# A change to a kernel

A Trainium2 kernel in Tile. Each change is traced through the code before it is run; then its result is given, and at the end why.

## The inputs

From the reference program:

~~~python
D_MODEL = 2048
BATCH = 1
SEQ = 256
DEPTH = 2
N_MIXERS = 2
N_S5 = (DEPTH + 1) // 2
N_CONV = DEPTH // 2
S5_GROUP = 16
S5_GROUPS = D_MODEL // S5_GROUP
S5_STATE = 64
S5_CHUNK = 128
DT_MIN = 1e-3
DT_MAX = 1e-1
CONV_WIDTH = 31
D_FF = ((8 * D_MODEL + 3 * 256 - 1) // (3 * 256)) * 256
ALPHA = (2 * DEPTH) ** 0.25
BETA = (8 * DEPTH) ** -0.25
LN_EPS = 1e-5
N_MOD = 6
kernel_name = 'hybrid_s5_conformer_conv_deepnorm_adaln'
_drawn_inputs = setup_inputs
def setup_inputs(seed: int = 0) -> dict:
    key = jax.random.key(seed)
    ks = jax.random.split(key, 24)
    f32 = jnp.float32
    D, G, P, I, F, W = D_MODEL, S5_GROUPS, S5_STATE, S5_GROUP, D_FF, CONV_WIDTH
    nrm = lambda k, shape, s: jax.random.normal(k, shape, f32) * s
    n_idx = jnp.arange(P, dtype=f32)
    return {
        'x': nrm(ks[0], (BATCH, SEQ, D), 1.0),
        'c': nrm(ks[1], (BATCH, D), 1.0),
        'ada_w': nrm(ks[2], (DEPTH, D, N_MOD * D), 0.1 * D ** -0.5),
        'ada_b': nrm(ks[3], (DEPTH, N_MOD * D), 0.01),
        'ln_g': 1.0 + nrm(ks[4], (DEPTH, 2, D), 0.01),
        'ln_b': nrm(ks[5], (DEPTH, 2, D), 0.01),
        's5_lam_re': -0.5 + nrm(ks[6], (N_S5, G, P), 0.01),
        's5_lam_im': math.pi * n_idx + nrm(ks[7], (N_S5, G, P), 0.01),
        's5_log_dt': jax.random.uniform(ks[8], (N_S5, G), f32, math.log(DT_MIN), math.log(DT_MAX)),
        's5_b_re': nrm(ks[9], (N_S5, G, P, I), (2 * I) ** -0.5),
        's5_b_im': nrm(ks[10], (N_S5, G, P, I), (2 * I) ** -0.5),
        's5_c_re': nrm(ks[11], (N_S5, G, I, P), (2 * P) ** -0.5),
        's5_c_im': nrm(ks[12], (N_S5, G, I, P), (2 * P) ** -0.5),
        's5_d': nrm(ks[13], (N_S5, D), 1.0),
        's5_w_glu': nrm(ks[14], (N_S5, D, 2 * D), BETA * D ** -0.5),
        'cv_w_pw1': nrm(ks[15], (N_CONV, D, 2 * D), D ** -0.5),
        'cv_w_dw': nrm(ks[16], (N_CONV, W, D), W ** -0.5),
        'cv_b_dw': nrm(ks[17], (N_CONV, D), 0.01),
        'cv_norm_g': 1.0 + nrm(ks[18], (N_CONV, D), 0.01),
        'cv_norm_b': nrm(ks[19], (N_CONV, D), 0.01),
        'cv_w_pw2': nrm(ks[20], (N_CONV, D, D), BETA * D ** -0.5),
        'ffn_w_gu': nrm(ks[21], (DEPTH, D, 2 * F), D ** -0.5),
        'ffn_w_down': nrm(ks[22], (DEPTH, F, D), BETA * F ** -0.5),
    }
def setup_inputs(seed=0):
    import zlib
    import numpy as np
    out = dict(_drawn_inputs(seed))
    spreads = {}
    factors = {'ada_b': 6.92,
     'ln_g': 2.769,
     'ln_b': 2.701,
     's5_lam_re': 64.0,
     's5_lam_im': 64.0,
     's5_log_dt': 64.0,
     's5_b_re': 64.0,
     's5_b_im': 64.0,
     's5_c_re': 64.0,
     's5_c_im': 64.0,
     'cv_b_dw': 8.0,
     'cv_norm_g': 64.0,
     'cv_norm_b': 64.0}
    for name, (base, spread) in spreads.items():
        noise = np.random.default_rng([zlib.crc32(name.encode()), seed]).standard_normal(out[name].shape)
        drawn = base * np.exp(spread * noise) if base else spread * noise
        out[name] = __import__('jax').numpy.asarray(drawn.astype(out[name].dtype))
    for name, factor in factors.items():
        out[name] = (out[name] * factor).astype(out[name].dtype)
    return out
~~~

## The kernel

This version passes the check below. Parts that the changes do not touch are left out, as marked.

~~~python
import math
from contextlib import ExitStack
import numpy as np
import concourse.bass as bass
import concourse.tile as tile
from concourse import mybir
from concourse.masks import make_identity
from concourse._compat import with_exitstack
F32 = mybir.dt.float32
F32R = mybir.dt.float32r
I32 = mybir.dt.int32
AF = mybir.ActivationFunctionType
ALU = mybir.AluOpType
ADD, SUB, MUL = ALU.add, ALU.subtract, ALU.mult
PSUM = bass.MemoryType.PSUM
P = 128
D = 2048
NCH = D // P
SEQ = 256
# ... lines 20 to 22 left out
CONV_G = 8
# ... lines 24 to 26 left out
EW = SEQ + 2
NS = 64
GI = 16
NPAIR = 64
# ... lines 31 to 34 left out
def _pi_pieces(bits, count):
    rest, pieces = math.pi / 2, []
    for _ in range(count):
# ... lines 38 to 40 left out
        pieces.append(p)
# ... lines 42 to 44 left out
class Ops:
    def __init__(self, nc, eng, pool, name="ops"):
        self.nc, self.e, self.pool, self.n, self.name = nc, eng, pool, 0, name
# ... lines 48 to 50 left out
        return self.pool.tile(list(shape), dtype, tag=self.name + tag if tag else name, name=name, bufs=bufs or 1)
    def ts(self, out, a, s1, op0, s2=None, op1=None):
        if op1 is None:
            self.e.tensor_scalar(out=out, in0=a, scalar1=s1, scalar2=None, op0=op0)
        else:
            self.e.tensor_scalar(out=out, in0=a, scalar1=s1, scalar2=s2, op0=op0, op1=op1)
# ... lines 57 to 63 stand in the diff
        u = self.tmp(k.shape, I32, tag="exp8")
        self.ts(u, t.bitcast(I32), 23, ALU.logical_shift_left)
        return u.bitcast(F32)
    def exp(self, out, x):
        sh = x.shape
# ... lines 69 to 71 left out
        self.ts(kf, kf, MAGIC, SUB)
        self.stt(r, kf, -0.693359375, xc, MUL, ADD)
        self.stt(r, kf, 2.12194440e-4, r, MUL, ADD)
        self.tt(z, r, r, MUL)
        self.ts(p, r, 1.9875691500e-4, MUL)
        for c in (1.3981999507e-3, 8.3334519073e-3, 4.1665795894e-2, 1.6666665459e-1):
            self.stt(p, p, c, r, ADD, MUL)
        self.stt(p, p, 5.0000001201e-1, z, ADD, MUL)
# ... lines 80 to 82 left out
        self.ts(k1, k1, MAGIC, SUB)
# ... lines 84 to 86 left out
    def sincos(self, s_out, c_out, x):
        sh = x.shape
        m, kf, r, z, sp, cp = (self.tmp(sh) for _ in range(6))
# ... lines 90 to 126 left out
class S5:
    def __init__(self, tc, const, ident, psum, psum_tag, psum2):
        self.psum2 = psum2
        self.tc, self.nc, self.ident = tc, tc.nc, ident
        self.psum, self.ptag = psum, psum_tag
        self.keep_ctx, self.work_ctx, self.mats_ctx = ExitStack(), ExitStack(), ExitStack()
        self.keep = self.keep_ctx.enter_context(tc.tile_pool(name="s5keep", bufs=1))
        self.cm = self.keep.tile([P, 4, NPAIR, GI], F32, name="cm")
        self.sel = self.keep.tile([P, 4, 2, 32], F32, name="sel")
        for q in range(4):
            p = 2 * (q % 2) + q // 2
            self.nc.vector.tensor_copy(out=self.sel[:, q], in_=bc(ident[:, 32 * p:32 * p + 32], 1, 2))
        self.fold = self.keep.tile([P, 32], F32, name="fold")
        for q in range(1, 4):
            self.nc.gpsimd.tensor_tensor(
                out=self.fold, in0=ident[:, 0:32] if q == 1 else self.fold, in1=ident[:, 32 * q:32 * q + 32], op=ADD)
        self.ap = const.tile([P, 2, NPAIR], F32, name="ap")
        self.qm, self.tq = {}, {}
        w = self.mats_ctx.enter_context(tc.tile_pool(name="s5mats", bufs=1, side="right"))
        self.mb = [w.tile([P, 2, 4, 2, 2, GI], F32, name=f"mb{i}") for i in range(2)]
        self.mc = [w.tile([P, 6, 4, 2, GI], F32, name=f"mc{i}") for i in range(2)]
        self.lz = [w.tile([P, 2, 2, P], F32, name=f"lz{i}") for i in range(2)]
        self.bd = [w.tile([P, P], F32, name=f"bd{i}") for i in range(2)]
        self.dd = [w.tile([P, P], F32, name=f"dd{i}") for i in range(2)]
        self.rh = [w.tile([P, 4, 2, HALF], F32, name=f"rho{i}") for i in range(2)]
        for i in range(2):
            for m in (self.mb, self.mc, self.bd, self.rh):
                self.nc.gpsimd.memset(m[i], 0.0)
# ... lines 155 to 201 left out
    def prep(self, pp):
# ... lines 203 to 219 left out
        wt = keep.tile([P, 8, 2, NPAIR], F32, name="wt")
        self.wt, self.half = wt[:, 1:], wt[:, 0]
# ... lines 222 to 252 left out
    def matrices(self, q, engines):
        nc, keep = self.nc, self.keep
        sl = slice(16 * q, 16 * q + 16)
        _, cfr, cfi, ar, ai = (bc(self.par[:, i, sl], 2, GI) for i in range(5))
# ... lines 257 to 284 left out
    def double(self, t, w, j, xt, yt, npair, v):
        n = 1 << j
        src = t[:, :, :, 0:n]
        if n == 1:
            src, xs, ys = t[:, :, :, 0], xt[:, :, :, 0], yt[:, :, :, 0]
            f = [bc(w[:, r, :], 1, 2) for r in range(2)]
        else:
            xs, ys = xt[:, :, :, 0:n], yt[:, :, :, 0:n]
# ... lines 293 to 296 left out
        for out, a, b, op in parts:
            last = v.tensor_tensor(out=out, in0=a, in1=b, op=op)
        return last
    def tables(self, ct, behind=()):
# ... lines 301 to 303 left out
        lo = 4 * (ct % 4)
        order = ExitStack()
# ... lines 306 to 313 left out
        order = ExitStack()
# ... lines 315 to 334 left out
        nc.scalar.copy(out=self.lz[ct % 2].rearrange("p h r b -> p (h r b)"), in_=bb)
# ... lines 336 to 349 left out
        for r_, end in ((0, False), (1, True)):
# ... lines 351 to 413 left out
):
    nc = tc.nc
    const = ctx.enter_context(tc.tile_pool(name="const", bufs=1))
    rawp = ctx.enter_context(tc.tile_pool(name="raw", bufs=4))
# ... lines 418 to 446 left out
    s5 = S5(tc, const, ident, auxp, "aux", pin_ctx.enter_context(tc.tile_pool(name="pin", bufs=2, space=PSUM)))
# ... lines 448 to 455 left out
    X = const.tile([P, NCH, SEQ], F32, name="X")
    c_rep = const.tile([P, NCH, 32], F32, name="c_rep")
    mod1 = const.tile([P, 6, NCH], F32, name="mod1")
    h_all = const.tile([P, 2 * NCH * EW], F32R, name="h")
    c_act = const.tile([P, NCH], F32, name="c_act")
    nc.scalar.activation(out=c_act, in_=c_col, func=AF.Sigmoid)
    nc.vector.tensor_tensor(out=c_act, in0=c_act, in1=c_col, op=MUL)
    nc.vector.tensor_copy(out=c_rep, in_=bc(c_act, 2, 32))
    mod = [const.tile([P, 6, NCH], F32, name="mod0"), mod1]
# ... lines 465 to 472 stand in the diff
            eng.dma_start(r[:, :kn, at:at + n], src[k0 * P:(k0 + kn) * P, c0:c0 + n].rearrange("(k p) n -> p k n", p=P))
            at += n
        return r
    class Later:
        def __init__(self):
            self.now, self.todo = 0, []
        def put(self, units, fn):
            self.todo.append((self.now + units, fn))
        def tick(self):
# ... lines 482 to 484 left out
            for _, fn in due:
# ... lines 486 to 489 left out
    later, turning = Later(), Later()
    def queue_behind(instructions):
        st = ExitStack()
        for i in instructions:
            st.enter_context(tc.issue_after(i.ins))
# ... lines 495 to 505 stand in the diff
            if kk == NCH - 1:
                part = tp.tile([P, 528], F32, tag="adas", name="adas", bufs=1)[:, :512][:, :n]
                nc.scalar.copy(out=part, in_=acc)
            yield
        nb, ch = n // P, c0 // P
        tr = aux("adat")
        for b in range(nb):
            nc.tensor.transpose(tr[:, b * P:(b + 1) * P], part[:, b * P:(b + 1) * P], ident)
        sums = tr[:, 1:1 + nb]
        with queue_behind([s5.ready]):
            nc.vector.tensor_reduce(
                out=sums, in_=tr[:, :n].rearrange("p (b q r) -> p b q r", q=4, r=32)[:, :, :, 0], axis=mybir.AxisListType.X, op=ADD)
        nc.vector.scalar_tensor_tensor(
            out=mod[layer][:, j, ch:ch + nb], in0=sums, scalar=plus_one(j), in1=ab_col[layer][:, 16 * j + ch:16 * j + ch + nb], op0=ADD, op1=ADD)
    class AdaQueue:
        def __init__(self, parts):
            self.todo = [(l, j, b, k) for l, j, b in parts for k in range(NCH if b == 0 else NCH // 2)]
            self.credit = 0.0
            self.rate = 0.0
            self.hold = False
            self.due, self.behind = [], False
        def run(self, marks=()):
# ... lines 528 to 541 left out
        def step(self):
            if not self.todo:
                return lambda: None
            layer, j, b0, k = self.todo.pop(0)
            nb = 4 - b0
            rows, n = 4 // nb, 512 * nb
            r = rawp.tile([P, 4, 512], F32, tag="raw", name="rawa").rearrange("p a b -> p (a b)").rearrange("p (k n) -> p k n", n=n)
# ... lines 549 to 551 left out
        def add(self, layer, j, b0, k, r):
            nb = 4 - b0
            rows, n = 4 // nb, 512 * nb
            if k == 0:
                self.acc = sp_ada.tile([P, D], F32, tag="adaacc", name="adaacc")
            acc = self.acc[:, :n]
            for i in range(rows):
                kk = rows * k + i
                if kk == 0:
                    nc.vector.tensor_scalar(out=acc, in0=r[:, 0], scalar1=c_act[:, 0:1], scalar2=None, op0=MUL)
                else:
                    nc.vector.scalar_tensor_tensor(out=acc, in0=r[:, i], scalar=c_act[:, kk:kk + 1], in1=acc, op0=MUL, op1=ADD)
            if kk < NCH - 1:
                return
            h = 32 * nb
            def total():
                ps = auxp.tile([P, 512], F32, tag="ada", name="adar", bufs=1)
                for b in range(nb):
                    nc.tensor.matmul(ps[32 * b:32 * b + 32, :], ones[:, 0:32], acc[:, 512 * b:512 * b + 512], start=True, stop=True)
                part = tp.tile([P, 528], F32, tag="adas", name="adas", bufs=1)[:, :512]
                nc.scalar.copy(out=part[:h], in_=ps[:h])
                later.put(1, lambda: turned(part))
            def turned(part):
                tr = aux("adat")
                for b in range(4):
                    nc.tensor.transpose(tr[:, b * h:(b + 1) * h], part[:h, b * P:(b + 1) * P], ident[:h, :h])
                nc.vector.scalar_tensor_tensor(
                    out=mod[layer][:, j, 4 * b0:].rearrange("p (b c) -> p c b", c=4),
                    in0=tr[:, :4 * h].rearrange("p (c b r) -> p c b r", b=nb, r=32)[:, :, :, 0],
                    scalar=plus_one(j), in1=ab_col[layer][:, 16 * j + 4 * b0:16 * j + 16].rearrange("p (b c) -> p c b", c=4),
                    op0=ADD, op1=ADD)
            later.put(1, total)
    def inverse_std(v, y, hv, t):
# ... lines 585 to 588 left out
        v.stt(y, t, 1.5849, y, SUB, MUL)
        c = 1.5 ** 0.2
        v.tt(t, y, y, MUL)
        v.tt(t, t, hv, MUL)
        v.stt(hv, t, 5.0 * c ** 2 / 3.0, t, SUB, MUL)
# ... lines 594 to 600 stand in the diff
            for k in range(2):
                nc.tensor.matmul(b[:, :SEQ], ones_m, z[:, k], start=k == 0, stop=k == 1)
            self.shift = self.sp.tile([P, SEQ], F32, tag="lnshift", name="shift", bufs=1)
            nc.scalar.copy(out=self.shift, in_=b[:, :SEQ])
            self.move(z)
        def move(self, z):
            nc.vector.tensor_tensor(out=z, in0=z, in1=bc(self.shift, 1, z.shape[1]), op=SUB)
        def add(self, i, z):
            sq = self.sp.tile([P, 2, SEQ], F32, tag="lnsq", name="lnsq", bufs=2)
            if i == 7 and self.halves:
                self.tail = z, sq
                self.marks = [nc.scalar.activation(out=sq[:, k], in_=z[:, k], func=AF.Square) for k in range(2)]
                return
            nc.scalar.activation(out=sq, in_=z, func=AF.Square)
            s = self.s
            if i == 0:
                self.first = (z, sq)
                return
            a, b = self.first or (s[:, 0], s[:, 1])
            self.first = None
            nc.vector.tensor_tensor(out=s[:, 0], in0=a, in1=z, op=ADD)
            if i == 6 and self.halves:
                self.behind = [lambda: nc.vector.tensor_tensor(out=s[:, 1], in0=b, in1=sq, op=ADD),
                               lambda: nc.vector.tensor_tensor(out=s[:, :, 0], in0=s[:, :, 0], in1=s[:, :, 1], op=ADD)]
            elif i < 7:
                nc.vector.tensor_tensor(out=s[:, 1], in0=b, in1=sq, op=ADD)
            else:
                self.tail = [(64, sq[:, 0]), (64, sq[:, 1])]
# ... lines 629 to 633 left out
        def finish(self, fill=None):
            sp, s = self.sp, self.s
            b = aux("lnsum")
            for k in range(2):
                for q in range(4):
                    t = slice(64 * q, 64 * q + 64)
                    nc.tensor.matmul(b[32 * q:32 * q + 32, 0:P], ones[:, 0:32], s[:, :, k, t], start=k == 0, stop=False)
            for n, (o, a) in enumerate(self.tail):
                for q in range(4):
                    t = slice(64 * q, 64 * q + 64)
                    mm = nc.tensor.matmul(b[32 * q:32 * q + 32, o:o + 64], ones[:, 0:32], a[:, t], start=False, stop=n == len(self.tail) - 1)
            if fill:
                with queue_behind([mm]):
                    next(fill)
            t, hv = (sp.tile([P, 64], F32, tag=n, name=n, bufs=1) for n in ("lnt", "lnhv"))
            yr = sp.tile([P, 2, 64], F32, tag="lny", name="lny", bufs=1)
            y = yr[:, 0]
            v = Ops(nc, nc.vector, sp)
# ... lines 652 to 658 stand in the diff
                mm = nc.tensor.matmul(rv[:, :, 64 * q:64 * q + 64], row_of[:, q, :], yr, start=True, stop=True)
            if fill:
                with queue_behind([mm]):
                    next(fill)
            return r
    def normal(z, r):
        n = z.shape[1]
# ... lines 666 to 690 stand in the diff
            if not feed:
                later.tick()
                ada.tick()
# ... lines 694 to 700 stand in the diff
                if u == 0:
                    with queue_behind(w.marks):
                        feed.start()
                    next(feed.fill, None)
                    feed(0)
                later.tick()
                if u + 1 < len(units):
                    feed(u + 1)
            turning.tick()
            last = u == len(units) - 1
            if u in before:
                before[u]()
            for part in [(b,) for b in range(len(acc))] if last and not in_turn else (tuple(range(len(acc))),):
                order = [(w.hi, k, h) for k in range(kn) for h in range(2)] + [(w.lo, k, 0) for k in range(kn)]
                if last and in_turn:
# ... lines 716 to 721 stand in the diff
                    for bank in part:
                        if wide:
                            nc.tensor.matmul(
                                acc[bank].rearrange("p a b -> p (a b)"), x[:, bank * HALF:(bank + 1) * HALF], wt[:, k], start=first, stop=end)
                            continue
                        for i, m in enumerate(banks[bank]):
# ... lines 728 to 734 stand in the diff
        for k in range(2):
            for t in range(2):
                o = k * SEQ + t * HALF
                nc.tensor.transpose(b[:, o:o + HALF], u[t][:, c0 + k * P:c0 + (k + 1) * P], ident)
        then(b.rearrange("p (k n) -> p k n", n=SEQ))
    def split(src, hi, lo):
        a = nc.scalar.copy(out=hi, in_=src)
        return a, nc.vector.tensor_tensor(out=lo, in0=src, in1=hi.bitcast(F32), op=SUB)
    class Feed:
        def __init__(self, stats, make, fill):
            self.stats, self.make, self.fill = stats, make, fill
            self.marks = []
# ... lines 747 to 756 stand in the diff
        hg, hb = const2.tile([P, NCH], F32, name=name + "g"), const2.tile([P, NCH], F32, name=name + "b")
        nc.vector.tensor_tensor(out=hg, in0=g, in1=sc1, op=MUL)
        nc.vector.tensor_tensor(out=hb, in0=b, in1=sc1, op=MUL)
        nc.vector.tensor_tensor(out=hb, in0=hb, in1=sh, op=ADD)
        return hg, hb
    def scaled(name, v, f):
        t = const2.tile([P, NCH], F32, name=name)
        nc.vector.tensor_scalar(out=t, in0=v, scalar1=f, scalar2=None, op0=MUL)
        return t
    def affine(out_, in_, g, b):
        return nc.scalar.activation(out=out_, in_=in_, func=AF.Identity, scale=g, bias=b)
    class Entry:
        def __init__(self, sp, stats, raw, hg, hb, xg, xb):
            self.sp, self.stats, self.hg, self.hb, self.xg, self.xb = sp, stats, hg, hb, xg, xb
            raw = raw.rearrange("p (k a n) -> p k a n", a=2, n=EW)
            self.hi, self.lo = raw[:, :, 0], raw[:, :, 1]
            for j, v in enumerate((hg, hb)):
                nc.scalar.copy(out=self.hi[:, :, SEQ + j], in_=v)
                nc.vector.tensor_tensor(out=self.lo[:, :, SEQ + j], in0=v, in1=self.hi[:, :, SEQ + j].bitcast(F32), op=SUB)
        def split(self, i):
            for ch in (2 * i, 2 * i + 1):
                g, hi = self.hg[:, ch:ch + 1], self.hi[:, ch, 0:SEQ]
# ... lines 779 to 787 left out
        def make(self, u):
            for i in (2 * u, 2 * u + 1):
                s2 = slice(2 * i, 2 * i + 2)
                h = self.sp.tile([P, 2, SEQ], F32, tag="hf", name="hf", bufs=2)
                for k in range(2):
                    ch = 2 * i + k
                    affine(h[:, k], X[:, ch], self.hg[:, ch:ch + 1], self.hb[:, ch:ch + 1])
                last = split(h, hh[:, s2], hl[:, s2])
                later.put(9 + i, lambda i=i: self.back(i))
            return last
        def panel(self, wsrc, segs, ahead, wp, then):
            sp = self.sp
            acc = [accp.tile([P, 2, SEQ], F32, tag="acc", name="acc").rearrange("p a b -> p (a b)") for _ in range(2)]
            acc += [aux("acc"), auxp.tile([P, 512], F32, tag="ada", name="acc", bufs=1)]
            w = ready.pop(0)
            last = []
            for u in range(4):
                coming = Unit(wp, wsrc, 4 * u + 4, 4, segs) if u < 3 else None
                order = [(wt, k, xx) for wt, xx in ((w.hi, self.hi), (w.lo, self.hi), (w.hi, self.lo)) for k in range(4)]
# ... lines 807 to 832 left out
            def final():
                nonlocal last
                with queue_behind(newest.marks):
                    held_back[:] = last = self.make(3)
            def constants():
                held_back.clear()
                cols = sp.tile([P, 4, 2], F32, tag="ecol", name="ecol", bufs=1)
                ts = [sp.tile([P, 2, SEQ], F32, tag="sg", name="sg", bufs=2) for _ in range(2)]
                with queue_behind([*last, *newest.marks]):
# ... lines 842 to 846 left out
                then([(ts[m // 2][:, m % 2], cols[:, m, 1:2], ts[m // 2]) for m in range(4)])
            later.put(4, final)
            turning.put(4, constants)
    def entry_gated(a, b, sp):
        s = sp.tile([P, SEQ], F32, tag="h0", name="h0", bufs=1)
# ... lines 852 to 858 stand in the diff
            if stats and stats.behind:
                with queue_behind([done]):
                    stats.behind.pop(0)()
        if stats is None:
            return
        i, z = ch // 2, X[:, ch:ch + 2]
        if i == 0:
            later.put(1, lambda: stats.begin(z))
            later.put(1, lambda: stats.add(0, z))
            for p in range(1, 8):
# ... lines 869 to 874 stand in the diff
        segs = [(off, 256), (width + off, 256)]
        if entry:
            def from_entry(vs):
                for i in range(2):
                    entry_gated(vs[i], vs[2 + i], sp)
                then(vs[0][2])
            entry.panel(wsrc, segs, [(256, 256), (width + 256, 256)], kw["wp"], from_entry)
            ada.credit = -3.0
            return
        acc = gemm(wsrc, 0, NCH, segs, xh, banks=((0, 2), (1, 3)), wide=wide, **kw)
        t = sp.tile([P, 2, SEQ], F32, tag="sg", name="sg", bufs=2)
        for i, ab in enumerate(acc):
            nc.scalar.activation(out=t[:, i], in_=ab[:, 1], func=AF.Sigmoid)
            nc.vector.tensor_tensor(out=t[:, i], in0=ab[:, 0], in1=t[:, i], op=MUL)
        if wide:
            turning.put(2, lambda: turned([t[:, 0], t[:, 1]], 0, then))
        else:
            then(t)
    def add_later(ys, gt, ch, stats, sp):
        yt = [sp.tile([P, 2, SEQ], F32, tag="sg", name="yt", bufs=2).rearrange("p a b -> p (a b)") for _ in range(2)]
        nc.scalar.copy(out=yt[0], in_=ys[0].rearrange("p a b -> p (a b)"))
# ... lines 896 to 898 left out
    def gu_cols(f):
        return [(f * P, 256), (DFF + f * P, 256)]
    class Output:
        def __init__(self, sp, g):
            self.sp, self.g = sp, g
            self.banks, self.xg = {}, {}
        def start(self):
            raw = rawp.tile([P, 4, 512], F32, tag="raw", name="lng").rearrange("p a b -> p (a b)")[0:3]
# ... lines 907 to 917 left out
        def rows_hi_hi_lo(self, raw):
            gb, lo = self.gr, ident[0:3, 2:3]
            hi = self.sp.tile([3, 1], F32, tag="lom", name="lom", bufs=1)
# ... lines 921 to 926 left out
        def scale(self, i, tag):
# ... lines 928 to 934 left out
                    b = auxp.tile([P, 512], F32, tag="ada", name="out", bufs=1)
# ... lines 936 to 938 left out
                    b = accp.tile([P, 2, SEQ], F32, tag="acc", name="out").rearrange("p a b -> p (a b)")
# ... lines 940 to 948 left out
        def finish(self, stats):
# ... lines 950 to 953 left out
            with tc.manual_schedule(engines={mybir.EngineType.PE}):
                b = accp.tile([P, 2, SEQ], F32, tag="acc", name="lnsum").rearrange("p a b -> p (a b)")
# ... lines 956 to 961 left out
                hi = sp.tile([P, 2], F32R, tag="lnmh", name="lnmh", bufs=1)
# ... lines 963 to 988 left out
            made = None
            for n in (0, 1, 2, 3, 4, 5, 6, 7):
                t, q, cols = place(n)
                bk, o, std = self.bank(t, q), self.o[:, n], y[:, t:t + 1]
                with queue_behind([made] if made else []):
# ... lines 994 to 996 left out
                    else:
                        made = nc.vector.scalar_tensor_tensor(out=o, in0=bk, scalar=std, in1=self.b[:, cols], op0=MUL, op1=ADD)
# ... lines 999 to 1001 left out
    def ffn(layer, gt, stats, wp, sp, fp, entry, ahead=None, output=None, follow=None):
        f0, out = 0, None
        for part, nf in enumerate((24, 20)):
# ... lines 1005 to 1028 left out
            for q in range(4):
# ... lines 1030 to 1037 left out
                    acc = [accp.tile([P, 2, SEQ], F32, tag="acc", name="acc") for _ in range(2)]
                    alone = {"acc": acc + [aux("acc").rearrange("p (a b) -> p a b", b=SEQ)], "banks": ((0, 1), (2,), (3,)), "apart": True}
                ys = gemm(ffn_w_down[layer], f0, nf, [(512 * q, 512)], chunks(f2), wp, ahead=ahead if last else None, wide=not last, **alone)
                if alone:
                    ys = [ys[0], (ys[1][:, 0], ys[2][:, 0])]
# ... lines 1043 to 1053 left out
    hh, hl = h2[:, :, 0], h2[:, :, 1]
    xh = chunks(h2)
# ... lines 1056 to 1066 left out
        for _ in range(n):
# ... lines 1068 to 1082 left out
    for i, _ in enumerate(s5.turn_mats()):
# ... lines 1084 to 1088 left out
    for j, s5.ready in enumerate(s5.quarter(0, nc.vector)):
# ... lines 1090 to 1107 left out
        return nc.scalar.copy(out=hmod[:, :, :, sk], in_=b[:, 0:4 * n].rearrange("p (h j k) -> p h j k", h=2, j=2))
# ... lines 1109 to 1125 left out
    def gelu(ct, u, y):
        vv, uu = y, u.rearrange("p (t c) -> p t c", t=2)
        def first(behind):
            nc.scalar.activation(out=uu, in_=vv, func=AF.Square, scale=math.sqrt(0.044715))
        def second(behind):
# ... lines 1131 to 1133 left out
        def third(behind):
            g = w.tile([P, SEQ], F32, tag="gl", name="gl", bufs=1)
            with queue_behind(behind):
                last = nc.vector.tensor_tensor(out=g.rearrange("p (t c) -> p t c", t=2), in0=uu, in1=vv, op=MUL)
# ... lines 1138 to 1148 left out
    tabs, held, coming = {}, None, None
# ... lines 1150 to 1152 left out
    def start_dense():
        nonlocal const2, wp
        const2 = ctx.enter_context(tc.tile_pool(name="const2", bufs=1, reuse_waits="tile"))
        wp = mctx.enter_context(tc.tile_pool(name="w", bufs=2, reuse_waits="tile"))
# ... lines 1157 to 1167 left out
    with tc.manual_schedule(engines={mybir.EngineType.PE}):
# ... lines 1169 to 1171 left out
        coming = 0, u, s5.drive(0, uh)
        with queue_behind([s5.last]):
            s5.factors()
        for _ in mats:
            pass
        ada_units(plan[0])
        for ct in range(NCH - 1):
# ... lines 1179 to 1194 left out
            coming = ct + 1, u, s5.drive(ct + 1, uh)
# ... lines 1196 to 1210 left out
    accp = None
    def last_scan():
# ... lines 1213 to 1216 left out
        accp = ctx.enter_context(tc.tile_pool(name="acc", bufs=4, space=PSUM))
# ... lines 1218 to 1224 left out
    ada = AdaQueue([(0, 3, 2), (0, 4, 0), (0, 5, 0)] + [(1, j, 0) for j in range(5)] + [(1, 5, 2)])
# ... lines 1226 to 1261 left out
    with mctx:
        sp = mctx.enter_context(tc.tile_pool(name="s", bufs=1, reuse_waits="tile"))
        sp_ada = mctx.enter_context(tc.tile_pool(name="ada", bufs=1, reuse_waits="tile"))
        stats = Stats("ln00", sp)
        def enter(name, stats, i, k, raw, pairs):
            layer, j = (i, 3) if k == 0 else (i + 1, 0)
# ... lines 1268 to 1276 left out
        bank = auxp.tile([P, 512], F32, tag="ada", name="acc", bufs=1)
        first = {"acc": [b.rearrange("p (a b) -> p a b", b=SEQ) for b in (aux("acc"), bank)], "before": {1: last_scan, 2: lambda: held_back.append(s5.end), 3: s5_end}}
        wide_raws = ExitStack()
        for i in range(8):
            if i == 1:
                raws[:] = [rawp] * 2 + [wide_raws.enter_context(tc.tile_pool(name="raw6", bufs=4, reuse_waits="tile"))] * 4
            if i == 7:
                raws[:] = [rawp]
                wide_raws.close()
                fp = f0ctx.enter_context(tc.tile_pool(name="f0", bufs=1, reuse_waits="tile"))
                raw = entry_raw(fp)
                entry = enter("f0", stats, 0, 0, raw, 7)
            with ExitStack() as order:
                if i == 0:
                    order.enter_context(tc.manual_schedule(engines={mybir.EngineType.PE}))
                gated(s5_w_glu[0], 256 * i, D, sp, lambda t, i=i: residual(t, mod[0][:, 2], 2 * i, stats), wp=wp, wide=i < 7,
                      ahead=(ffn_w_gu[0], gu_cols(0)) if i == 7 else None, **(first if i == 0 else {}))
# ... lines 1294 to 1299 left out
        ada.hold = False
        entry.split(7)
        stats = Stats("ln01", sp)
        ada.rate, ada.behind = 0.77, True
# ... lines 1304 to 1307 left out
        cp = cvctx.enter_context(tc.tile_pool(name="cv", bufs=1, reuse_waits="tile"))
        V = cp.tile([P, NCH, SEQ], F32, name="V")
        LP = WIDTH - 1 + SEQ + 1
        LS = 4 * CONV_G - 4 + SEQ
# ... lines 1312 to 1318 left out
        cstats = Stats("cln", sp)
        ada.rate = 0.25
# ... lines 1321 to 1328 left out
        def taps_matrix(c):
            lw = cp.tile([P, 4, CONV_G, 32], F32, tag="lw", name="lw", bufs=3)
# ... lines 1331 to 1334 left out
        def conv_in(i, t):
# ... lines 1336 to 1341 left out
            vs = [cp.tile([P, 4, LS], F32, tag="vs", name="vs", bufs=3) for _ in range(1 if mine else 2)]
# ... lines 1343 to 1348 left out
            else:
                later.put(wait - 3, to_scratch)
                later.put(wait - 2, lambda: conv_copies(scr[i], vs))
            for k, v in enumerate(vs):
                lw = taps_matrix(ch + k)
                later.put(wait + k, lambda k=k, v=v, lw=lw: conv_out(ch + k, v, lw))
# ... lines 1355 to 1358 left out
            for m in range(0, WIDTH, n):
                js = list(range(m, min(m + n, WIDTH)))
                later.put(begin + m // n, lambda js=js: conv_taps(ch + 1, acc, z[1], js, 0, js[-1] == WIDTH - 1))
        def half(k, ahead=None):
            c = 14 + k
            acc = gemm(cv_w_pw1[0], 0, NCH, [(P * c, P), (D + P * c, P)], xh, wp, banks=((1,), (0,)), wide=False, step=8, ahead=ahead)
            s = sp.tile([P, 2, SEQ], F32, tag="sg", name="sg", bufs=2)[:, 0]
            z = pad[1][:, k]
            nc.scalar.activation(out=s, in_=acc[0][:, 0], func=AF.Sigmoid)
            nc.vector.tensor_tensor(
                out=z[:, WIDTH - 1:LP - 1].rearrange("p (c t) -> p t c", t=2), in0=acc[1][:, 0].rearrange("p (t c) -> p t c", t=2),
                in1=s.rearrange("p (t c) -> p t c", t=2), op=MUL)
            v, lw = cp.tile([P, 4, LS], F32, tag="vs", name="vs", bufs=3), taps_matrix(c)
            if k == 0:
                nc.sync.dma_start(scr[7][:, :1], pad[1][:, :1])
                later.put(1, lambda: conv_copies(scr[7], [v]))
            return z, v, lw
        def conv_end(first, second):
            (_, v0, lw0), (z, v1, lw1) = first, second
            acc0, acc1 = (aux("conv")[:, :SEQ] for _ in range(2))
            conv_groups(acc0, v0, lw0, CONV_G, range(2))
            conv_spread(z, v1)
            conv_groups(acc0, v0, lw0, CONV_G, range(2, CONV_G))
            conv_groups(acc1, v1, lw1, V_FROM // 4)
            sums = cp.tile([P, SEQ], F32, tag="vacc", name="vacc", bufs=2)
            conv_taps(15, sums, z, list(range(V_FROM, WIDTH)), V_FROM, True)
            o, a, shift = V[:, 14].rearrange("p (t c) -> p c t", t=2), acc0.rearrange("p (c t) -> p c t", t=2), cstats.shift.rearrange("p (t c) -> p c t", t=2)
# ... lines 1386 to 1393 stand in the diff
            for j in js:
                a = sums[(j - begin) % 2]
                if j == begin:
                    nc.vector.tensor_scalar(out=a, in0=z[:, j:j + SEQ], scalar1=w[:, j:j + 1], scalar2=cb_col[:, ch:ch + 1], op0=MUL, op1=ADD)
                elif j == begin + 1 and ch == 3:
                    nc.vector.tensor_scalar(out=a, in0=z[:, j:j + SEQ], scalar1=w[:, j:j + 1], scalar2=None, op0=MUL)
                elif j == begin + 1:
                    shift = cstats.shift.rearrange("p (t c) -> p c t", t=2)
                    nc.vector.scalar_tensor_tensor(out=pairs(a), in0=pairs(z[:, j:j + SEQ]), scalar=w[:, j:j + 1], in1=shift, op0=MUL, op1=SUB)
# ... lines 1403 to 1406 left out
            if ch == 15:
                nc.vector.tensor_tensor(out=acc, in0=acc, in1=V[:, ch], op=ADD)
                return
            y = sp.tile([P, SEQ], F32, tag="h0", name="conv", bufs=1)
            nc.vector.tensor_tensor(out=y, in0=acc, in1=V[:, ch], op=ADD)
            o = V[:, ch].rearrange("p (t c) -> p c t", t=2)
# ... lines 1413 to 1427 left out
                b = accp.tile([P, 2, SEQ], F32, tag="acc", name="spread").rearrange("p a b -> p (a b)")[:, :LS]
# ... lines 1429 to 1431 left out
        def conv_groups(acc, vs, lw, n, part=None):
            for g in part or range(n):
                for q in range(4):
                    nc.tensor.matmul(
                        acc[32 * q:32 * q + 32, :], lw[:, q, g, :], vs[:, q, 4 * g:4 * g + SEQ], start=g == 0, stop=g == n - 1)
        def conv_out(ch, vs, lw):
            acc = aux("conv")[:, :SEQ]
            conv_groups(acc, vs, lw, CONV_G)
            o, a = V[:, ch].rearrange("p (t c) -> p c t", t=2), acc.rearrange("p (c t) -> p c t", t=2)
            if ch < 2:
                nc.vector.tensor_scalar(out=o, in0=a, scalar1=cb_col[:, ch:ch + 1], scalar2=None, op0=ADD)
                if ch == 1:
                    later.put(1, lambda: cstats.begin(V[:, 0:2]))
                    later.put(1, lambda: cstats.add(0, V[:, 0:2]))
                return
            nc.vector.scalar_tensor_tensor(
                out=o, in0=a, scalar=cb_col[:, ch:ch + 1], in1=cstats.shift.rearrange("p (t c) -> p c t", t=2), op0=ADD, op1=SUB)
            there(ch)
        for i in range(7):
# ... lines 1451 to 1472 stand in the diff
            for k in range(2):
                ch = 2 * i + k
                gcol, bcol = cg_col[:, ch:ch + 1], cnb_col[:, ch:ch + 1]
                nc.scalar.activation(out=h[:, k], in_=V[:, ch], func=AF.Sigmoid, scale=gcol, bias=bcol)
                m1 = affine(V[:, ch], V[:, ch], gcol, bcol)
# ... lines 1478 to 1509 stand in the diff
                cvctx.close()
                fp = f1ctx.enter_context(tc.tile_pool(name="f1", bufs=1, reuse_waits="tile"))
        ada.hold = False
        stats = Stats("ln11", sp, halves=True)
        ada.rate = 0.5
        output = Output(sp, ln_gb(1, 1)[0])
        ffn(1, mod[1][:, 5], stats, wp, sp, fp, entry, output=output)
        output.finish(stats)
        f1ctx.close()
_INS = ["x", "c", "ada_w", "ada_b", "ln_g", "ln_b", "s5_lam_re", "s5_lam_im", "s5_log_dt", "s5_b_re", "s5_b_im",
        "s5_c_re", "s5_c_im", "s5_d", "s5_w_glu", "cv_w_pw1", "cv_w_dw", "cv_b_dw", "cv_norm_g", "cv_norm_b",
        "cv_w_pw2", "ffn_w_gu", "ffn_w_down"]
def kernel(**inputs):
# ... lines 1523 to 1526 left out
    for name in _INS:
        a = np.ascontiguousarray(inputs[name])
        arrays[f"in_{name}_dram"] = a
        args.append(nc.dram_tensor(f"in_{name}_dram", a.shape, mybir.dt.from_np(a.dtype), kind="ExternalInput").ap())
    args.append(nc.dram_tensor("out_0_dram", (1, SEQ, D), F32, kind="ExternalOutput").ap())
# ... lines 1532 to 1535 left out
~~~

## The check

Each version is built for the chip and then run in the instruction-level simulator with its race detector on. The run must end, and the outputs must be finite and agree with the reference within bounds. A version can fail by a data race, a semaphore race, a deadlock, NaN or inf, wrong values, a read of memory that it has not written, or a refusal by the build. The simulator fills memory that was never written with NaN and refuses most reads of bytes that still belong to an earlier tile. Tile gives a tile its slot at its first write; tiles of one tag take their slots in the order in which the code first writes them, while other ready work may be reordered; a deadlock over slots is found when the kernel is built. The race detector takes semaphore waits and drains, with what follows from them, as order. Queue order serves between TensorE's matmuls and transposes, except in the row-tile case below; on another engine it does not order a compute instruction's write after an earlier compute instruction's read, whatever the distance. It also counts as data races, when nothing orders them, two engines on one PSUM bank and 32-partition quadrant, reads included; two matmuls from different row tiles of one tiling mode into one bank and quadrant; and two Pool instructions in which different Q7 cores both read or both write the same 16 partitions, the cores being counted from each operand's start partition. A wait on an engine's compute instruction covers its earlier compute instructions. Most reads of SBUF or PSUM bytes last written under another tensor's name are refused, padding included.

## Change 1, to the kernel above

~~~diff
--- before.py
+++ after.py
@@ -57,7 +57,7 @@
     def tt(self, out, a, b, op):
         return self.e.tensor_tensor(out=out, in0=a, in1=b, op=op)
     def stt(self, out, a, s, b, op0, op1):
-        self.e.scalar_tensor_tensor(out=out, in0=a, scalar=s, in1=b, op0=op0, op1=op1)
+        return self.e.scalar_tensor_tensor(out=out, in0=a, scalar=s, in1=b, op0=op0, op1=op1)
     def pow2(self, k):
         t = self.tmp(k.shape, tag="exp7")
         self.ts(t, k, MAGIC + 127.0, ADD)
@@ -465,8 +465,9 @@
     raws = [rawp]
     def load_unit(src, k0, kn, segs, eng=nc.sync):
         r = raws[0].tile([P, 4, 512], F32, tag="raw", name="raw")
-        if kn > 4:
-            r = r.rearrange("p a b -> p (a b)").rearrange("p (k n) -> p k n", k=kn)
+        width = sum(n for _, n in segs)
+        if width != 512:
+            r = r.rearrange("p a b -> p (a b)").rearrange("p (k n) -> p k n", n=width)
         raws.append(raws.pop(0))
         at = 0
         for c0, n in segs:
@@ -495,11 +496,11 @@
         return st
     def plus_one(j):
         return 0.0 if j in (0, 3) else 1.0
-    def ada_block(layer, j, c0, n):
+    def ada_block(layer, j, c0, n, loads=()):
         acc = auxp.tile([P, 512], F32, tag="ada", name="ada", bufs=1)[:, :n]
         kn = 2048 // n
         for u in range(NCH // kn):
-            r = load_unit(ada_w[layer], kn * u, kn, [(j * D + c0, n)])
+            r = loads[u] if u < len(loads) else load_unit(ada_w[layer], kn * u, kn, [(j * D + c0, n)])
             for k in range(kn):
                 kk = kn * u + k
                 nc.tensor.matmul(acc[32 * (k % 4):32 * (k % 4) + 32, :], c_rep[:, kk, :], r[:, k, :], start=kk < 4, stop=kk >= NCH - 4)
@@ -594,7 +595,7 @@
         v.stt(y, hv, 1.25 * c ** 4, y, ADD, MUL)
     class Stats:
         def __init__(self, name, sp, halves=False):
-            self.sp, self.halves, self.behind = sp, halves, []
+            self.sp, self.halves, self.behind, self.then = sp, halves, [], None
             self.s = sp.tile([P, 2, 2, SEQ], F32, tag="lns", name=name + "_s", bufs=1)
         def begin(self, z):
             b = aux("shift")
@@ -652,7 +653,10 @@
             nc.scalar.activation(out=t, in_=b[:, 0:64], func=AF.Square, scale=math.sqrt(0.5) / D)
             v.stt(hv, b[:, 64:P], 0.5 / D, t, MUL, SUB)
             inverse_std(v, y, hv, t)
-            v.stt(yr[:, 1], b[:, 0:64], 1.0 / D, y, MUL, MUL)
+            end = v.stt(yr[:, 1], b[:, 0:64], 1.0 / D, y, MUL, MUL)
+            if self.then:
+                with queue_behind([end]):
+                    self.then()
             r = aux("lnrep")
             rv = r.rearrange("p (a t) -> p a t", t=SEQ)
             for q in range(4):
@@ -666,25 +670,36 @@
         nc.vector.tensor_tensor(out=z, in0=z, in1=bc(r[:, :SEQ], 1, n), op=MUL)
         return nc.vector.tensor_tensor(out=z, in0=z, in1=bc(r[:, SEQ:], 1, n), op=SUB)
     class Unit:
-        def __init__(self, wp, wsrc, k0, kn, segs, behind=()):
-            r = load_unit(wsrc, k0, kn, segs)
+        def __init__(self, wp, wsrc, k0, kn, segs, behind=(), raw=None):
+            r = load_unit(wsrc, k0, kn, segs) if raw is None else raw
             self.hi = wp.tile([P, 4, 512], F32R, tag="whi", name="whi")
             self.lo = wp.tile([P, 4, 512], F32R, tag="wlo", name="wlo")
+            width = sum(n for _, n in segs)
+            hi, lo = self.hi, self.lo
+            if width != 512:
+                self.hi, self.lo = (t.rearrange("p a b -> p (a b)").rearrange("p (k n) -> p k n", n=width) for t in (hi, lo))
+            if raw is not None:
+                self.raw = raw
+                return
+            if width != 512:
+                r = r.rearrange("p k n -> p (k n)").rearrange("p (a b) -> p a b", a=4)
             with queue_behind([*behind, *held_back]):
-                if kn > 4:
-                    r = r.rearrange("p k n -> p (k n)").rearrange("p (a b) -> p a b", a=4)
                 ks = slice(0, min(kn, 4))
-                m1 = nc.scalar.copy(out=self.hi[:, ks], in_=r[:, ks])
-                m2 = nc.vector.tensor_tensor(out=self.lo[:, ks], in0=r[:, ks], in1=self.hi[:, ks].bitcast(F32), op=SUB)
-            if kn > 4:
-                self.hi, self.lo = (t.rearrange("p a b -> p (a b)").rearrange("p (k n) -> p k n", k=kn) for t in (self.hi, self.lo))
+                m1 = nc.scalar.copy(out=hi[:, ks], in_=r[:, ks])
+                m2 = nc.vector.tensor_tensor(out=lo[:, ks], in0=r[:, ks], in1=hi[:, ks].bitcast(F32), op=SUB)
             self.marks = [m1, m2]
             nonlocal newest
             newest = self
+        def split_hi(self):
+            for k, r in enumerate(self.raw):
+                nc.scalar.copy(out=self.hi[:, k], in_=r)
+        def split_lo(self, k):
+            m = nc.vector.tensor_tensor(out=self.lo[:, k], in0=self.raw[k], in1=self.hi[:, k].bitcast(F32), op=SUB)
+            self.marks = [m, m]
     ready, held_back, newest = [], [], None
     def gemm(wsrc, k0, kch, segs, x2, wp, feed=None, ahead=None, banks=((0, 1), (2, 3)), before={}, acc=None, wide=True, apart=False, step=4):
         in_turn = acc is not None and not apart
-        acc = acc or [accp.tile([P, 2, SEQ], F32, tag="acc", name="acc") for _ in range(2)]
+        acc = acc or [accp.tile([P, 2, SEQ], F32, tag="acc", name="acc") for _ in range(len(banks))]
         units = list(range(0, kch, step))
         for u, u0 in enumerate(units):
             kn = min(step, kch - u0)
@@ -694,7 +709,7 @@
             if ready:
                 w = ready.pop(0)
             else:
-                w = Unit(wp, wsrc, k0 + u0, kn, segs, feed.marks if feed and u == 1 else ())
+                w = Unit(wp, wsrc, k0 + u0, kn, segs, feed.marks if feed else ())
             if not feed:
                 ada.run(w.marks[1:] if ada.behind else ())
             if feed:
@@ -716,6 +731,8 @@
                     order.sort(key=lambda o: o[1])
                 if feed:
                     order = [(wt, k, h) for wt, h in ((w.hi, 0), (w.lo, 0), (w.hi, 1)) for k in range(kn)]
+                    if u == 0:
+                        order = [(wt, k, 0) for k in range(kn) for wt in (w.hi, w.lo)] + [(w.hi, k, 1) for k in range(kn)]
                 for n, (wt, k, h) in enumerate(order):
                     x = x2(u0 + k)[:, h]
                     first, end = u == 0 and n == 0, last and n == len(order) - 1
@@ -728,7 +745,7 @@
                             nc.tensor.matmul(
                                 acc[bank][:, i], wt[:, k, m * P:(m + 1) * P], x, start=first and i == 0, stop=end and i == len(banks[bank]) - 1)
         if ahead:
-            ready.append(Unit(wp, ahead[0], 0, 4, ahead[1]))
+            ready.append(Unit(wp, ahead[0], 0, 2048 // sum(n for _, n in ahead[1]), ahead[1]))
         return acc
     def turned(u, c0, then):
         b = aux("turned")
@@ -747,10 +764,7 @@
         def start(self):
             self.r = self.stats.finish(self.fill)
         def __call__(self, u):
-            for i in (2 * u, 2 * u + 1):
-                marks = self.make(i, self.r)
-                if i == 1:
-                    self.marks = marks
+            self.marks = self.make(u, self.r)
     def chunks(t):
         return lambda k: t[:, k]
     def fold(name, g, b, sc1, sh):
@@ -852,7 +866,7 @@
         nc.vector.tensor_scalar(out=b[0], in0=b[0], scalar1=b[1], scalar2=None, op0=SUB)
         nc.scalar.activation(out=s, in_=b[0], func=AF.Sigmoid)
         nc.vector.scalar_tensor_tensor(out=a[0], in0=a[0], scalar=a[1], in1=s, op0=SUB, op1=MUL)
-    def residual(y, gt, ch, stats=None):
+    def residual(y, gt, ch, stats=None, soon=False):
         for k in range(2):
             done = nc.vector.scalar_tensor_tensor(
                 out=X[:, ch + k], in0=y[k] if type(y) is tuple else y[:, k], scalar=gt[:, ch + k:ch + k + 1], in1=X[:, ch + k], op0=MUL, op1=ADD)
@@ -869,6 +883,8 @@
                 later.put(1 if p == 1 else 2 + p % 2, lambda p=p: stats.move(X[:, 2 * p:2 * p + 2]))
         elif i == 1 and later.todo:
             later.put(1, lambda: stats.add(1, z))
+        elif soon:
+            later.put(i, lambda: stats.add(i, z))
         else:
             stats.add(i, z)
     def gated(wsrc, off, width, sp, then, entry=None, wide=True, **kw):
@@ -1386,8 +1402,9 @@
             nc.vector.scalar_tensor_tensor(out=o, in0=a, scalar=cb_col[:, 14:15], in1=shift, op0=ADD, op1=SUB)
             cstats.last(0, V[:, 14])
             o, a, b = V[:, 15].rearrange("p (t c) -> p c t", t=2), *(x.rearrange("p (c t) -> p c t", t=2) for x in (acc1, sums))
-            nc.vector.tensor_tensor(out=o, in0=a, in1=b, op=ADD)
+            made = nc.vector.tensor_tensor(out=o, in0=a, in1=b, op=ADD)
             cstats.last(1, V[:, 15])
+            return made
         def conv_taps(ch, acc, z, js, begin, last):
             w, sums = taps[ch], (acc, V[:, ch])
             pairs = lambda x: x.rearrange("p (c t) -> p c t", t=2)
@@ -1451,22 +1468,34 @@
             ada.hold = i > 5
             gated(cv_w_pw1[0], 256 * i, D, sp, lambda t, i=i: conv_in(i, t), entry if i == 0 else None, wp=wp)
         first = half(0)
-        second = half(1, (cv_w_pw2[0], [(0, 512)]))
+        second = half(1, (cv_w_pw2[0], [(0, 1024)]))
+        loads = [load_unit(ada_w[1], 4 * u, 4, [(5 * D, 512)]) for u in range(4)]
         later.flush()
+        spare = [cp.tile([P, 4, CONV_G, 32], F32, tag="lw", name="raw2", bufs=3).rearrange("p a b c -> p (a b c)"),
+                 cp.tile([P, 4, LS], F32, tag="vs", name="raw2", bufs=3).rearrange("p a b -> p (a b)")[:, :1024]]
+        for k, t in enumerate(spare):
+            nc.sync.dma_start(t, cv_w_pw2[0][(2 + k) * P:(3 + k) * P, 0:1024])
+        coming = Unit(wp, None, 2, 2, [(0, 1024)], raw=spare)
+        ready.append(coming)
+        coming.split_hi()
         with tc.manual_schedule(engines={mybir.EngineType.PE}):
-            conv_end(first, second)
+            made = conv_end(first, second)
+        with queue_behind([made]):
+            coming.split_lo(0)
+        cstats.then = lambda: coming.split_lo(1)
         def swish(i, r):
             s2 = slice(2 * i, 2 * i + 2)
-            if i == 0:
+            if i < 2:
                 h = sp.tile([P, 2, SEQ], F32, tag="hf", name="hf", bufs=2)
-                for ch in range(2):
+                for k in range(2):
+                    ch = 2 * i + k
                     gcol, bcol = cg_col[:, ch:ch + 1], cnb_col[:, ch:ch + 1]
                     normal(V[:, ch:ch + 1], r)
-                    m1 = nc.scalar.activation(out=h[:, ch], in_=V[:, ch], func=AF.Sigmoid, scale=gcol, bias=bcol)
+                    m1 = nc.scalar.activation(out=h[:, k], in_=V[:, ch], func=AF.Sigmoid, scale=gcol, bias=bcol)
                     nc.vector.tensor_scalar(out=V[:, ch], in0=V[:, ch], scalar1=gcol, scalar2=bcol, op0=MUL, op1=ADD)
-                    nc.vector.tensor_tensor(out=h[:, ch], in0=h[:, ch], in1=V[:, ch], op=MUL)
-                    m2 = nc.vector.tensor_copy(out=hh[:, ch], in_=h[:, ch])
-                    nc.vector.tensor_tensor(out=hl[:, ch], in0=h[:, ch], in1=hh[:, ch].bitcast(F32), op=SUB)
+                    nc.vector.tensor_tensor(out=h[:, k], in0=h[:, k], in1=V[:, ch], op=MUL)
+                    m2 = nc.vector.tensor_copy(out=hh[:, ch], in_=h[:, k])
+                    nc.vector.tensor_tensor(out=hl[:, ch], in0=h[:, k], in1=hh[:, ch].bitcast(F32), op=SUB)
                 return m1, m2
             normal(V[:, s2], r)
             h = sp.tile([P, 2, SEQ], F32, tag="hf", name="hf", bufs=2)
@@ -1478,32 +1507,35 @@
             nc.vector.tensor_tensor(out=h, in0=h, in1=V[:, s2], op=MUL)
             return split(h, hh[:, s2], hl[:, s2])
         def fill():
-            blocks = [ada_block(1, 5, 0, 512), ada_block(1, 5, 512, 512)]
+            blocks = [ada_block(1, 5, 0, 512, loads), ada_block(1, 5, 512, 512)]
             units = [b for b in blocks for _ in range(4)]
             for n in (3, 2):
                 for _ in range(n):
                     next(units.pop(0))
                 yield
-            for i, b in enumerate(units + blocks):
-                later.put(1 + i, lambda b=b: next(b, None))
+            later.put(2, lambda: next(blocks[0], None))
+            for i, b in enumerate(units + blocks[1:]):
+                later.put(4 + i, lambda b=b: next(b, None))
         feed = Feed(cstats, swish, fill())
         ada.hold = False
         ada.finish(1, 2)
         stats = Stats("ln10", sp)
-        ada.rate = 0.6
+        ada.rate = 0.9
         f1ctx = ExitStack()
-        for q in range(4):
+        for q in (0, 2, 3):
             if q == 3:
                 ada.hold = True
                 raw = entry_raw(fp)
                 entry = enter("f1", stats, 1, 0, raw, 6)
-            wide = q in (1, 2)
-            ys = gemm(cv_w_pw2[0], 0, NCH, [(512 * q, 512)], xh, wp, feed if q == 0 else None,
-                      ahead=(ffn_w_gu[1], gu_cols(0)) if q == 3 else None, wide=wide)
+            wide = q == 2
+            kw = {"feed": feed, "banks": ((0, 1), (2, 3), (4, 5), (6, 7)), "step": 2} if q == 0 else {}
+            ys = gemm(cv_w_pw2[0], 0, NCH, [(512 * q, 512 if q else 1024)], xh, wp,
+                      ahead=(ffn_w_gu[1], gu_cols(0)) if q == 3 else None, wide=wide, **kw)
             if wide:
                 add_later(ys, mod[1][:, 2], 4 * q, stats, sp)
-            for i in range(0 if wide else 2):
-                residual(ys[i], mod[1][:, 2], 4 * q + 2 * i, stats)
+                continue
+            for i, y in enumerate(ys):
+                residual(y, mod[1][:, 2], 4 * q + 2 * i, stats, q == 0 and i > 1)
                 if q == 3:
                     entry.split(6 + i)
             if q == 0:
~~~

### Trace

Step 1. The hunks in order.
- `stt` returns its instruction.
- `load_unit` reshapes a "raw" tile by the sum of segment widths instead of by `kn > 4`.
- `ada_block` takes preloaded `loads`.
- `Stats` gains `then`, called behind the last `stt` of `finish`.
- `Unit` takes `raw`, reshapes whi/wlo by width, and splits through local `hi`, `lo` over `ks`; `split_hi` and `split_lo` are new.
- `gemm` allocates `len(banks)` "acc" tiles, passes `feed.marks` for every u, reorders u == 0, and sizes the ahead unit as 2048 // width.
- `Feed.__call__` makes one pair per call.
- `residual` gains `soon`; `conv_end` returns `made`.
- The conv tail adds 4 ada loads, two `spare` tiles (tags "lw" and "vs") and a raw `Unit`; `swish` treats i < 2 per channel.
- `fill` and the final loop over q change: q = 0 now covers 1024 columns with step 2 and 4 banks.

Step 2. `load_unit` shapes. For `[(0, 1024)]`, the tile [P, 4, 512] becomes [P, 2, 1024]. The DMA fills `r[:, :kn, at:at + n]` with kn = 2, which is all 2048 elements. For a 256-wide `half`, it becomes [P, 8, 256] with kn = 8, again full. For a 512-wide load it stays [P, 4, 512]. The raw side is complete in each case.

Step 3. The ahead unit. `half(1, (cv_w_pw2[0], [(0, 1024)]))` reaches `ready.append(Unit(wp, ahead[0], 0, 2048 // sum(...), ahead[1]))`, so k0 = 0, kn = 2, segs = [(0, 1024)]. In `Unit`, `hi, lo = self.hi, self.lo` keep the [P, 4, 512] views, while `self.hi` and `self.lo` become [P, 2, 1024]. `r` is viewed back as [P, 4, 512] with `a=4`. Do the splits cover all of it?

The lines are `ks = slice(0, min(kn, 4))`, then `nc.scalar.copy(out=hi[:, ks], in_=r[:, ks])`, then the subtraction into `lo[:, ks]`. With kn = 2, ks is slice(0, 2), which is rows 0 and 1 of 512 elements: elements 0 to 1023. In the [P, 2, 1024] view that is k = 0 alone. Elements 1024 to 2047, which are k = 1, are written by neither instruction.

The older cases differ. kn = 8 at width 256 gives ks = 0..4, which is full; kn = 4 at width 512 is full. Only the new width above 512 falls short.

Step 4. Does anything else write k = 1 before the read? `raw` is None here, so neither `split_hi` nor `split_lo` runs on this unit; those go only to `coming`. No printed line writes `w.hi[:, 1]` for it.

The q = 0 gemm has step 2, so kn = 2. At u = 0 it pops this unit. Its order is `[(wt, k, 0) for k in range(kn) for wt in (w.hi, w.lo)] + [(w.hi, k, 1) ...]`: (hi,0), (lo,0), (hi,1), (lo,1), then hi with h = 1. The banks are ((0,1),(2,3),(4,5),(6,7)), so (hi,1) reads `wt[:, 1, m*P:(m+1)*P]` for m = 0..7, elements 1024 to 2047. Every one of these bytes is unwritten under this tile's name. They still belong to an earlier whi tile in that slot (wp has bufs=2 and has been rotated many times). The read is refused. The finding is certain on every schedule, since no wait can supply a missing writer.

Step 5. Does it recur? Units at u = 2..7 come from `Unit(wp, wsrc, k0 + u0, kn, segs, ...)` with kn = 2 and the same 1024 width, so each has the same hole. `coming` at u = 1 is filled by `split_hi` over both k and by `split_lo(0)` and `split_lo(1)`; it is complete.

Step 6. Is something met earlier, such as the spare tiles? The "lw" tile holds 4·8·32 = 1024 elements. The "vs" tile holds 4·LS with LS = 32 − 4 + 256 = 284, which is 1136, cut to 1024. Both DMAs fill what is read. Among first writes of "lw", channels 14 and 15 get theirs from `taps_matrix`, then the spare comes: three slots, with the spare taking one whose reader is an earlier `conv_out`, emitted before or in `later.flush()`. For "vs", channel 14 is written by `conv_copies` in the flush, then the spare, then `v1` in `conv_spread`; the three live together. No cycle of slots appears.

Step 7. Raw slots. Four `loads` occupy all four rawp slots once the ahead unit's raw is split. The next printed "raw" writer is the second ada block's `load_unit`. In `fill`, three `next` calls on block 0 and then a fourth consume `loads` 0 to 3 before block 1's first `next`, so slots come free. Block 1's "ada" bank (bufs=1) is first written after block 0's copy into `part`, which is emitted on the fourth `next`. Its "adas" tile is written at later slot 6, after block 0's end at slot 2. That closes as well.

Step 8. whi and wlo slots. `half(1)` has two units, then the ahead unit and `coming`: each takes the slot of a unit whose matmuls are already emitted. `coming.marks` is set by `split_lo`; the popped unit 0 has `marks` for `queue_behind(w.marks)`. No attribute is missing.

Step 9. PSUM. Four acc tiles at q = 0 against bufs=4 in accp: each is one 2 KiB bank. `first = u == 0 and n == 0` with `i == 0` clears each bank once, and the second column block finds its bits clear and overwrites, as the Trainium skill's PSUM page allows for disjoint columns. `Feed` makes pair u for channels 2u and 2u + 1, matching step 2. Nothing fails there.

Step 10. Weighing. The k = 1 half of the 1024-wide units is read without any writer, starting at the first q = 0 matmuls with (hi,1). The places checked before it close on the printed lines, with parts of the conv code left out. The forecast is a refused read of another tile's or unwritten bytes.

Verdict before the run: it reads memory that it has not written, or goes out of bounds (chance of passing: 3 in 100).

### Result

The version read memory that it had not written, or went out of bounds.

~~~text
RuntimeError: Attempt to read data for sbuf tensor whi_11938 (id: 1230) accessed memory that's potentially conflicting with
  - whi_11748 (line 675, id: 1223)
~~~

## Trying a fix

Steps 3 and 4 found it: `whi_11938` is a 1024-wide unit's `self.hi`, made at line 675, whose rows 2 and 3 `ks` leaves unwritten; those bytes still belong to `whi_11748`. `ks` must count 512-element rows, `kn * width // 512`, which fills whi and wlo alike.

~~~diff
--- before.py
+++ after.py
@@ -685,5 +685,5 @@
                 r = r.rearrange("p k n -> p (k n)").rearrange("p (a b) -> p a b", a=4)
             with queue_behind([*behind, *held_back]):
-                ks = slice(0, min(kn, 4))
+                ks = slice(0, kn * width // 512)
                 m1 = nc.scalar.copy(out=hi[:, ks], in_=r[:, ks])
                 m2 = nc.vector.tensor_tensor(out=lo[:, ks], in0=r[:, ks], in1=hi[:, ks].bitcast(F32), op=SUB)
~~~

At kn 2 and width 1024 the slice now spans all four rows, so both splits write k = 0 and k = 1. Widths 512 and 256 keep their earlier slices. No tile or instruction is added. The remaining risk is a second fault in the preloaded ada blocks, the spare tiles or the reordered feed, which the refused read hid; the trace found none there, so passing is likely. Chance of passing: 86 in 100.

The patched version passed the check.

The passing run confirms that the refused read is gone with the spare tiles and preloaded blocks in place; it was not run on a chip. The patch cures the fault: the missing halves of whi and wlo are really written. No order is added and nothing of the change is given up. No other printed place needs mending.

## Why change 1 failed

The rule is the checker's stated refusal of a read of bytes that still belong to an earlier tile. Before the change the same `ks` was protected by its loads: 512 wide with 4 chunks, or narrower with more. By the code a chip would be harmed too: in each unit split this way, half the weights would be an earlier unit's data (not run).

The trace in hindsight. Step 3 decided it, and steps 4 and 5 carried it to the matmuls. One detail of step 6 is wrong: it puts channel 14's `conv_copies` in the flush, but `half(0)` queues it with `later.put(1, ...)`, and the gemm of `half(1)` calls `later.tick()` before the flush, so it is most likely emitted there (the body of `tick` is left out). The order that step 6 needs, `conv_copies` before the spare, holds either way. Step 6 rested partly on left-out conv lines; the patched version keeps both spare tiles and passed.

To carry over. When a change lets a tile be viewed at a new width, recompute in elements every slice that still indexes the old view, and check that the writes cover all that the new view reads.
